# A change to a kernel

A Trainium2 kernel in raw Bass. Each change is traced through the code before it is run; then its result is given, and at the end why.

## The inputs

From the reference program:

~~~python
D_MODEL = 1024
BATCH = 1
SEQ = 512
DEPTH = 2
N_MIXERS = 2
N_GDN_LAYERS = (DEPTH + N_MIXERS - 1) // N_MIXERS
N_MLA_LAYERS = DEPTH // N_MIXERS
GDN_HEADS = 8
GDN_HEAD_DIM = 128
GDN_KEY_DIM = GDN_HEADS * GDN_HEAD_DIM
GDN_VALUE_DIM = GDN_HEADS * GDN_HEAD_DIM
GDN_CONV = 4
GDN_CHUNK = 64
GDN_IN = 2 * GDN_KEY_DIM + 2 * GDN_VALUE_DIM + 2 * GDN_HEADS
MLA_HEADS = 8
MLA_NOPE = 128
MLA_ROPE = 64
MLA_V = 128
MLA_Q_RANK = 384
MLA_KV_RANK = 256
MLA_IN = MLA_Q_RANK + MLA_KV_RANK + MLA_ROPE
ROPE_THETA = 10000.0
Q_BLOCK = 128
D_FF = ((8 * D_MODEL + 3 * 256 - 1) // (3 * 256)) * 256
N_MOD = 6
EPS = 1e-6
DEPTH_2 = 1
RET_HEADS = 4
RET_QK_DIM = 128
RET_V_DIM = 256
RET_CHUNK = 128
ATTN_Q_HEADS = 16
ATTN_KV_HEADS = 2
ATTN_HEAD_DIM = 64
WINDOW = 128
ATTN_BLOCK = 128
D_FF_2 = -(-8 * D_MODEL // (3 * 256)) * 256
RET_QK = RET_HEADS * RET_QK_DIM
RET_V = RET_HEADS * RET_V_DIM
ATTN_Q = ATTN_Q_HEADS * ATTN_HEAD_DIM
ATTN_KV = ATTN_KV_HEADS * ATTN_HEAD_DIM
def setup_inputs(seed=0):
    out = dict(first_inputs(seed))
    for name, value in second_inputs(seed + 1).items():
        if name != "x":
            out[name + "_2"] = value
    return out
def setup_inputs(seed=0):
    import zlib
    import numpy as np
    out = dict(_drawn_inputs(seed))
    spreads = {}
    factors = {'gdn_norm_g': 3.941,
     'mla_q_norm_g': 8.0,
     'mla_kv_norm_g': 7.739,
     'ln1_g_2': 3.765,
     'b_in_2': 2.796,
     'ret_norm_g_2': 8.0,
     'attn_sinks_2': 64.0,
     'ln2_g_2': 12.15,
     'lnf_g_2': 7.718}
    for name, (base, spread) in spreads.items():
        noise = np.random.default_rng([zlib.crc32(name.encode()), seed]).standard_normal(out[name].shape)
        drawn = base * np.exp(spread * noise) if base else spread * noise
        out[name] = __import__('jax').numpy.asarray(drawn.astype(out[name].dtype))
    for name, factor in factors.items():
        out[name] = (out[name] * factor).astype(out[name].dtype)
    return out
~~~

## The kernel

This version passes the check below. Parts that the changes do not touch are left out, as marked.

~~~python
import numpy as np
import concourse.bass as bass
from concourse import mybir
from contextlib import ExitStack
P = 128
DM, T, NT = 1024, 512, 4
KC = DM // P
SLAB = 2048
EPS = 1e-6
DFF = 2816
FA, FB = 16, 6
GH = 8
N_AB, N_GDN, N_OUT = 1, 16, 4
N_GUA, N_DNA, N_GUB, N_DNB = FA, KC, FB, KC // 2
N_FFN = N_GUA + N_DNA + N_GUB + N_DNB
N_MIN, N_MLA = 3, 16
# ... lines 17 to 21 left out
G_MIN = G_FFN0 + N_FFN
G_MLA = G_MIN + N_MIN
G_MOUT = G_MLA + N_MLA
# ... lines 25 to 37 left out
V = {}
def _vec(name, n, at=[0]):
    V[name] = at[0]
# ... lines 41 to 45 left out
NV = sum((8, 96, 16, 16, 96, 1, 1, 1, 3, 2, 8, 8, 42, 8, 8, 8, 16, 1, 4, 2, 1, 4))
C_ID, C_ONE, C_NEG, C_CAUS = 0, 128, 256, 384
# ... lines 48 to 50 left out
        self.eng, self.sem, self.base, self.at, self.i, self.per = eng, sem, 0, 0, None, 0
    def enter(self, i, per):
        self.i, self.per, self.at = i, per, 0
    def leave(self, n):
        assert self.at == self.per, (self.at, self.per)
        self.base, self.at, self.i = self.base + n * self.per, 0, None
    def link(self, ins):
        ins.then_inc(self.sem, 1)
        if self.i is None:
            self.base += 1
            self.eng.wait_ge(self.sem, self.base)
        else:
            self.at += 1
            self.eng.wait_ge(self.sem, self.i * self.per + (self.base + self.at))
class Slab:
    def __init__(self, b, i=None, step=0):
        self.b, self.i, self.step, self.slot = b, i, step, b % 2
    def plus(self, k):
        return self.b + k if self.i is None else self.i * self.step + (self.b + k)
    def prior(self, k=0, times=1):
        n = ((self.b - self.slot) // 2 + k) * times
        return n if self.i is None else self.i * (self.step // 2 * times) + n
    def next(self, k=1):
        return Slab(self.b + k, self.i, self.step)
def at(base, i=None, step=0):
    return base if i is None else i * step + base
def loop(eng, n, body, chain=None, per=0):
    with eng.Fori(0, n) as i:
        if chain:
            chain.enter(i, per)
        body(i)
    if chain:
        chain.leave(n)
def build(nc, slabs, ada, vecs, consts, masks, rope, vbias, pos, xin, out):
    fp32, f32r, i32 = mybir.dt.float32, mybir.dt.float32r, mybir.dt.int32
    ALU, ACT, AX = mybir.AluOpType, mybir.ActivationFunctionType, mybir.AxisListType
    V_, S_, T_ = nc.vector, nc.scalar, nc.tensor
    ctx = ExitStack()
    with ctx:
        def sb(name, shape, dt=fp32, scope=ctx):
            return scope.enter_context(nc.sbuf_tensor(name, shape, dt))
# ... lines 92 to 95 left out
        hi = [sb(f"hi{s}", [P, SLAB], f32r) for s in range(2)]
        lo = [sb(f"lo{s}", [P, SLAB], f32r) for s in range(2)]
        vec = sb("vec", [P, NV])
        cst = sb("cst", [P, NC_])
        ident, ones, neg, caus = (cst[:, c:c + P] for c in (C_ID, C_ONE, C_NEG, C_CAUS))
        mod = sb("mod", [P, 96])
        eps = vec[:, V["eps"]:V["eps"] + 1]
        gsc = sb("gsc", [P, 4 * KC])
        hH = sb("hH", [P, KC, T], f32r)
        hL = sb("hL", [P, KC, T], f32r)
        small = sb("small", [P, 64])
        posi = sb("posi", [P, T], i32)
        swp = sb("swp", [P, 2 * P])
        D = [ctx.enter_context(nc.psum_tensor(f"D{i}", [P, 2, T], fp32)) for i in range(4)]
        first = ExitStack()
# ... lines 111 to 159 left out
        craw = sb("craw", [P, 6, T], scope=mla)
        cH = sb("cH", [P, 5, T], f32r, mla)
        cL = sb("cL", [P, 5, T], f32r, mla)
        mcos = sb("mcos", [P, T], scope=mla)
        msin = sb("msin", [P, T], scope=mla)
        qn = sb("qn", [P, 2, T], scope=mla)
        qr0 = sb("qr0", [P, T], scope=mla)
        qr = sb("qr", [P, T], scope=mla)
        kn = sb("kn", [P, 2, T], scope=mla)
        vt = sb("vt", [P, NT, 2 * P], scope=mla)
        pr = sb("pr", [P, 2, T], scope=mla)
        pT = sb("pT", [P, 2, T], scope=mla)
        krp = sb("krp", [P, T], scope=mla)
        nsq = sb("nsq", [P, 2, T], scope=mla)
        ntm = sb("ntm", [P, 2, T], scope=mla)
        mrs = sb("mrs", [P, T], scope=mla)
# ... lines 176 to 199 left out
        hi_ready, lo_ready, slab_done = sem("hi_ready"), sem("lo_ready"), sem("slab_done")
        bank_free = [sem("bank_free0"), sem("bank_free1")]
# ... lines 202 to 207 left out
        hh_ready, h_ready = sem("hh_ready"), sem("h_ready")
# ... lines 209 to 213 left out
        def product(pe, s, kc, nt, H, L, between={}):
# ... lines 215 to 240 left out
        def h_batch(pe, hb):
            return lambda k: pe.wait_ge(h_ready, KC * hb + k + 1)
        def product_t(pe, s, kc, H, L, width=2 * P, between={}):
# ... lines 244 to 256 left out
        def split_hi(act, s, n=SLAB):
            act.wait_ge(slab_in[s.slot], s.prior(1, 16))
            if s.i is not None or s.b > 2:
                act.wait_ge(slab_done, s.plus(-1))
            S_.activation(hi[s.slot][:, 0:n], raw[s.slot][:, 0:n], ACT.Copy).then_inc(hi_ready, 1)
        def split_lo(dve, s, n=SLAB):
            dve.wait_ge(hi_ready, s.plus(1))
            V_.tensor_tensor(lo[s.slot][:, 0:n], raw[s.slot][:, 0:n], hi[s.slot][:, 0:n],
                             ALU.subtract).then_inc(lo_ready, 1)
# ... lines 266 to 275 left out
            def body(i):
                for j in range(2):
                    ada_chunks(pool, chain, Slab(ADA0 + j, i, 2))
# ... lines 279 to 325 left out
        def x_squares_act(act):
            for j, c in enumerate((0, 2, 6)):
                act.wait_ge(*((xb_in, 16) if c >= 4 else (xa_in, 16)))
                S_.activation(xsq[:, 2 * j:2 * j + 2, :], x[:, c:c + 2, :], ACT.Square,
                              scale=DM ** -0.5).then_inc(xsq_ready, 1)
# ... lines 331 to 407 left out
        def norm_pe(pe, n, nsq, chunks=range(KC)):
# ... lines 409 to 421 left out
        def norm_act(act, n, nrs, ntm, shift, to_h=True, then=None):
# ... lines 423 to 437 left out
        def norm_dve(dve, n, hb, nrs, ntm, gain, shift, then=None):
# ... lines 439 to 460 left out
        def to_h_dve(dve, hb, src):
            for c in range(KC):
                dve.wait_ge(hh_ready, KC * hb + c + 1)
                V_.tensor_tensor(hL[:, c, :], src[:, c, :], hH[:, c, :], ALU.subtract).then_inc(h_ready, 1)
# ... lines 465 to 469 left out
            def body(i):
                for j in range(2):
                    split_hi(act, Slab(base + j + 2, i, 2))
            loop(act, n // 2, body)
        def add_dve(dve, base, n, nt, gate):
            def body(i):
                for j in range(2):
                    s = Slab(base + j, i, 2)
                    dve.wait_ge(slab_done, s.plus(1))
                    for m in range(nt):
                        last = add_chunk(s, m, at(nt * j + m, i, 2 * nt), gate)
# ... lines 481 to 492 stand in the diff
            for m in range(2):
                pe.wait_ge(fsq_ready, KC * f + KC - 1 + m)
                last = T_.matmul(D[2][:, 0, :], ones, sg[:, m, :], start=False, stop=(m == 1))
            last.then_inc(fss_ready, 1)
        def final_act(act, base, f):
            for j in range(N_OUT):
# ... lines 499 to 505 left out
                S_.activation(to[:, 0, :], x[:, 2 * j, :], ACT.Square, scale=DM ** -0.5).then_inc(fsq_ready, 1)
                act.wait_ge(bank_free[s.slot], s.prior(1))
                S_.activation(to[:, 1, :], x[:, 2 * j + 1, :], ACT.Square, scale=DM ** -0.5).then_inc(fsq_ready, 1)
# ... lines 509 to 531 left out
        PAIR = 4
# ... lines 533 to 589 left out
        def rates_dve_2(dve, chain):
            L = chain.link
# ... lines 592 to 857 left out
        def gdn_dve(dve, chain):
            L = chain.link
# ... lines 860 to 895 left out
                V_.tensor_tensor(ks[:], ks[:], (fs if x else xi)[:], ALU.mult).then_inc(gg["kn"], 1)
# ... lines 897 to 977 left out
                def queries():
                    w("eg_in", 32 * (p + 1))
                    L(V_.tensor_copy(egl[:], qd[:].rearrange("p m (t n) -> p m t n", t=NT)[:, :, :, P - 1]))
                    w("qn", p + 1)
                    V_.tensor_tensor(qd[:], qs[p % 2][:], qd[:], ALU.mult).then_inc(gg["qdd"], 1)
# ... lines 983 to 1082 left out
            def fill(n):
                for _ in range(n):
                    next(ahead)
# ... lines 1086 to 1116 left out
                def turn(lv, m, to):
                    for b in heads[m]:
                        last = T_.transpose(blk(to, b), blk(xi if lv else zi, b), ident)
                    last.then_inc(gg["xt"], 1)
                def scores():
                    w("qn", p + 1)
                    if p:
                        w("osq", 4 * p)
                    for b in range(2 * NT):
                        last = T_.matmul(blk(D[2], b), blk(ks, b), blk(qp, b), start=True, stop=True)
                    last.then_inc(gg["qk"], 1)
# ... lines 1128 to 1260 left out
        def linear_pe(pe, base, n, kc, nt, H, L, ready, ada_base=None):
            per = 2 if ada_base is None else 4
            def body(i):
                for j in range(per):
                    s = Slab(base + j + (per if i is not None else 0), i, per)
                    if i is None and j == 0:
                        product_first(pe, s, kc, nt, H, L, ready)
                    else:
                        product(pe, s, kc, nt, H, L)
                    if per == 4:
                        ada_pe(pe, Slab(ada_base + j + (4 if i is not None else 0), i, 4), 1)
            body(None)
            loop(pe, n // per - 1, body)
        def ffn_pe(pe, base, f, hb, n, ada_base=None):
# ... lines 1275 to 1282 left out
                def body(i):
                    s = Slab(base, i, 2)
                    act.wait_ge(slab_done, s.plus(1))
                    S_.activation(sg[:], D[s.slot][:], ACT.Silu).then_inc(bank_free[s.slot], 1)
                    split_hi(act, s.next(2))
                    u = s.next()
                    act.wait_ge(bank_free[u.slot], u.prior(1))
                    S_.activation(aH[:, bass.ds(at(0, i, 2), 2), :], af[:], ACT.Copy).then_inc(aH_ready, 1)
                    split_hi(act, u.next(2))
# ... lines 1292 to 1297 left out
        def ffn_dve(dve, base, f, gate):
            for part, (ng, nd) in enumerate(((N_GUA, N_DNA), (N_GUB, N_DNB))):
                def body(i):
# ... lines 1301 to 1303 left out
                    dve.wait_ge(slab_done, u.plus(1))
                    dve.wait_ge(bank_free[s.slot], s.prior(1))
                    V_.tensor_tensor(af[:], sg[:], D[u.slot][:], ALU.mult).then_inc(bank_free[u.slot], 1)
                    dve.wait_ge(aH_ready, at(11 * f + part * FA // 2 + 1, i, 1))
                    two = bass.ds(at(0, i, 2), 2)
                    V_.tensor_tensor(aL[:, two, :], af[:], aH[:, two, :], ALU.subtract).then_inc(aL_ready, 1)
                    split_lo(dve, u.next(2))
                loop(dve, ng // 2, body)
                if nd == N_DNA:
                    add_dve(dve, base + ng, nd, 1, gate)
                else:
# ... lines 1315 to 1321 stand in the diff
        C1, C2 = 6.28125, 0.0019350051879882812
        C3 = 2 * np.pi - C1 - C2
        csq = (qn[:, 0], qn[:, 1], kn[:, 0], kn[:, 1], pT[:, 0])
        def angles_dve(dve, chain):
            L = chain.link
            dve.wait_ge(tab_in, 32)
            L(V_.tensor_copy(qr0[:], posi[:]))
            L(V_.tensor_scalar(qr0[:], qr0[:], vec[:, V["freq"]:V["freq"] + 1], None, ALU.mult))
            for dst, turn in ((msin, 0.0), (mcos, 0.25)):
                L(V_.tensor_scalar(qr[:], qr0[:], float(0.5 / np.pi), turn, ALU.mult, ALU.add))
                L(V_.tensor_scalar(qr[:], qr[:], MAGIC, None, ALU.add))
                L(V_.tensor_scalar(qr[:], qr[:], -MAGIC, None, ALU.add))
                L(V_.scalar_tensor_tensor(out=dst[:], in0=qr[:], scalar=-C1, in1=qr0[:], op0=ALU.mult, op1=ALU.add))
                L(V_.scalar_tensor_tensor(out=dst[:], in0=qr[:], scalar=-C2, in1=dst[:], op0=ALU.mult, op1=ALU.add))
                L(V_.scalar_tensor_tensor(out=dst[:], in0=qr[:], scalar=-C3, in1=dst[:], op0=ALU.mult, op1=ALU.add))
# ... lines 1337 to 1521 stand in the diff
        b_col = lambda o, i=None, step=0: vec[:, bass.ds(at(V["b_in"] + o, i, step), 1)]
        pairs = lambda ap: ap.unsqueeze(1).to_broadcast([P, 2, T])
# ... lines 1524 to 1527 left out
        def ret_pe(pe):
            def body(i):
                for m in range(2):
                    w = lambda n, k=1, per=1: pe.wait_ge(rs_[n], at(m * per + k, i, 2 * per))
                    s = Slab(G_RET + HS * m, i, 2 * HS)
                    def swap():
                        pe.wait_ge(bank_free[s.slot], s.prior(1))
                        for e in range(2):
                            last = T_.matmul(D[2][:, e, :], swp[:, P:2 * P], qk[:, e, :], start=True, stop=True)
                        last.then_inc(rs_["sw"], 1)
# ... lines 1538 to 1603 left out
        def ret_dve(dve, chain):
            def body(i):
                L = chain.link
                for m in range(2):
# ... lines 1608 to 1653 left out
                    two = bass.ds(at(2 * m, i, 4), 2)
                    V_.tensor_tensor(rL[:, two, :], ry[:], rH[:, two, :], ALU.subtract).then_inc(rs_["L"], 1)
            loop(dve, 2, body, chain, 4)
        def merge_pe(pe, base, H, L):
            def body(i):
                product(pe, Slab(base + 1, i, 2), KC, 2, H, L)
                product(pe, Slab(base + 2, i, 2), KC, 2, hH, hL)
# ... lines 1661 to 1663 left out
            def body(i):
                s = Slab(base, i, 2)
                u = s.next()
                act.wait_ge(slab_done, s.plus(1))
                for m in range(2):
                    last = S_.activation(qk[:, m, :], D[s.slot][:, m, :], ACT.Sigmoid, bias=b_col(bias0 + m, i, 2))
                last.then_inc(bank_free[s.slot], 1)
                split_hi(act, u.next())
                act.wait_ge(bank_free[u.slot], u.prior(1))
                split_hi(act, u.next(2))
            loop(act, N_OUT, body)
        def merge_dve(dve, chain, base, add):
            def body(i):
# ... lines 1677 to 1681 left out
                two = mg[:, bass.ds(at(0, i, 2), 2), :]
# ... lines 1683 to 1746 left out
                    def turn(v):
                        w("pn", v + 1, AU)
                        if v:
                            w("pt", v, AU)
                        for b in range(NT):
                            for k in range(2):
                                last = T_.transpose(four(D[2])[:, b, k * P:k * P + P],
                                                    four(prb[v % 2])[:, b, k * P:k * P + P], ident)
                        last.then_inc(as_["tr"], 1)
# ... lines 1756 to 1784 left out
        def swa_act(act):
            def body(i):
                for j in range(2):
# ... lines 1788 to 1795 left out
                    def exps(v):
# ... lines 1797 to 1800 left out
                        for b in range(NT):
                            S_.activation(four(prb[k])[:, b, :], four(sco[k])[:, b, :], ACT.Exp,
                                          bias=amx[k][:, b:b + 1], accum_out=asum[k][:, b:b + 1])
# ... lines 1804 to 1816 left out
        def swa_dve(dve, chain):
            def body(i):
                L = chain.link
# ... lines 1820 to 1822 left out
                for j in range(2):
# ... lines 1824 to 1830 left out
                    def maxima(v):
# ... lines 1832 to 1845 left out
                        two = lambda t_: t_.rearrange("p (h e) -> p h e", h=2)
# ... lines 1847 to 1865 left out
                    two = bass.ds(at(2 * j, i, 4), 2)
                    V_.tensor_tensor(rL[:, two, :], D[s.slot][:], rH[:, two, :], ALU.subtract).then_inc(as_["L"], 1)
# ... lines 1868 to 1875 left out
        def _(sp):
# ... lines 1877 to 1929 left out
                def body(i):
                    k = 0
                    for j in range(per):
                        load_slab(sp, Slab(g + j, i, per))
                        for _ in range(ada_per[j]):
                            load_ada(sp, Slab(a + k, i, sum(ada_per)))
                            k += 1
                loop(sp, n, body)
            def alone(g, n):
                def body(i):
                    for j in range(2):
                        load_slab(sp, Slab(g + j, i, 2))
# ... lines 1942 to 1958 left out
        def _(pe):
# ... lines 1960 to 1973 left out
            gdn_pe(pe)
            final_pe(pe, G_GOUT, KC, hH, hL, h_batch(pe, 1), 0)
# ... lines 1976 to 1982 stand in the diff
            merge_pe(pe, G_GR, rH, rL)
            kv_pe(pe)
# ... lines 1985 to 1989 left out
        def _(pool):
            chain = Chain(pool, pool_chain)
            pool.wait_ge(cact_ready, 1)
            pool.wait_ge(gg["kn"], 1)
            ada_pool(pool, chain)
        @block.scalar
        def _(act):
            act.wait_ge(vec_in, 16)
            S_.activation(cact[:], vec[:, V["c"]:V["c"] + KC], ACT.Silu).then_inc(cact_ready, 1)
            S_.activation(small[0:GH, 0:1], vec[0:GH, V["a_log"]:V["a_log"] + 1], ACT.Exp).then_inc(gg["row"], 1)
            act.wait_ge(pad_ready, 1)
            S_.activation(cpad[:, :, 0], vec[:, V["c"]:V["c"] + KC], ACT.Silu).then_inc(pad_ready, 1)
# ... lines 2002 to 2005 left out
            for g in range(4):
                if g >= 2:
                    first_act(act, g)
                for c in (2 * g, 2 * g + 1):
                    act.wait_ge(xg_ready, c + 1)
                    S_.activation(hH[:, c, :], xnt[:, c % 2, :], ACT.Identity,
                                  bias=mod[:, c:c + 1]).then_inc(hh_ready, 1)
# ... lines 2013 to 2018 left out
            split_hi(act, Slab(G_GOUT + 1))
            final_act(act, G_GOUT, 0)
            norm_act(act, 1, nrs[:], af, col(mod, MD(0, 3)), then=G_FFN0 + 1)
# ... lines 2022 to 2028 stand in the diff
            ffn_act(act, G_FFN1, 1, 3)
            norm_act(act, 4, nrs[:], None, None, to_h=False)
# ... lines 2031 to 2046 left out
        def _(dve):
# ... lines 2048 to 2064 left out
            dve.wait_ge(mod_ready, 2)
            gain_cols(chain, 2, "mix_g", 1, 1)
# ... lines 2067 to 2073 stand in the diff
            ffn_dve(dve, G_FFN1, 1, gate_col(1, 5))
            norm_x_dve(dve, 4, nrs[:], col(vec, V["fin_g"]))
            norm_dve(dve, 5, 6, rst[:].rearrange("p a n -> p (a n)"), rsq, col(vec, V["ln1"]), zero, G_RET + 1)
# ... lines 2077 to 2176 left out
def _rope_tables():
# ... lines 2178 to 2181 left out
    for half in (64, 32):
        inv = (np.float32(10000.0) ** (-np.arange(half, dtype=np.float32) / np.float32(half))).astype(np.float32)
        ang = (t[None] * inv[j % half][:, None]).astype(np.float64)
# ... lines 2185 to 2217 left out
~~~

## The check

Each version is built for the chip and then run in the instruction-level simulator with its race detector on. The run must end, and the outputs must be finite and agree with the reference within bounds. A version can fail by a data race, a semaphore race, a deadlock, NaN or inf, wrong values, a read of memory that it has not written, or a refusal by the build. The simulator fills memory that was never written with NaN and refuses most reads of bytes that still belong to an earlier tile. The race detector takes semaphore waits and drains, with what follows from them, as order. Queue order serves between TensorE's matmuls and transposes, except in the row-tile case below; on another engine it does not order a compute instruction's write after an earlier compute instruction's read, whatever the distance. It also counts as data races, when nothing orders them, two engines on one PSUM bank and 32-partition quadrant, reads included; two matmuls from different row tiles of one tiling mode into one bank and quadrant; and two Pool instructions in which different Q7 cores both read or both write the same 16 partitions, the cores being counted from each operand's start partition. A wait on an engine's compute instruction covers its earlier compute instructions. Most reads of SBUF or PSUM bytes last written under another tensor's name are refused, padding included.

## Change 1, to the kernel above

~~~diff
--- before.py
+++ after.py
@@ -481,12 +481,12 @@
                     last.then_inc(bank_free[s.slot], 1)
                     split_lo(dve, s.next(2))
             loop(dve, n // 2, body)
-        def final_pe(pe, base, kc, H, L, ready, f):
+        def final_pe(pe, base, kc, H, L, ready, f, begun=False):
             for j in range(N_OUT):
                 s = Slab(base + j)
-                if j == 0:
+                if j == 0 and not begun:
                     product_first(pe, s, kc, 2, H, L, ready)
-                else:
+                elif j:
                     product(pe, s, kc, 2, H, L)
             pe.wait_ge(fold_ready, 3 * f + 3)
             T_.matmul(D[2][:, 0, :], ones, af[:, 0, :], start=True, stop=False)
@@ -1315,7 +1315,7 @@
                     final_dve(dve, base + ng, gate, 2 * f + 1)
                 base += ng + nd
         ms = {n: sem("m_" + n) for n in ("ang", "trig", "sq", "ss", "rs", "cn", "cH", "cL", "ksw", "kr", "sw", "qr", "sc",
-                                         "mx", "ex", "pn", "tr", "pt", "pv")}
+                                         "mx", "ex", "pn", "tr", "pt", "pv", "half_done", "half_free", "c4")}
         MS = (128 + 64) ** -0.5
         MAGIC = 12582912.0
         PI = float(np.float32(np.pi)) - 2.4e-7
@@ -1337,185 +1337,386 @@
                 L(V_.tensor_scalar(dst[:], dst[:], 2 * np.pi * turn, PI, ALU.add, ALU.min))
                 V_.tensor_scalar(dst[:], dst[:], -PI, None, ALU.max).then_inc(ms["ang"], 1)
         def mla_in_pe(pe):
+            def q_squares():
+                for c in range(3):
+                    pe.wait_ge(ms["sq"], c + 1)
+                    last = T_.matmul(D[2][:, 0, :], ones, csq[c], start=(c == 0), stop=(c == 2))
+                last.then_inc(ms["ss"], 1)
             product_first(pe, Slab(G_MIN), KC, 2, hH, hL, h_batch(pe, 3))
-            for j in range(1, N_MIN):
-                product(pe, Slab(G_MIN + j), KC, 2, hH, hL)
-            for c in range(5):
+            product(pe, Slab(G_MIN + 1), KC, 2, hH, hL)
+            product(pe, Slab(G_MIN + 2), KC, 2, hH, hL, {5: q_squares})
+        def kv_squares_pe(pe):
+            for c in (3, 4):
                 pe.wait_ge(ms["sq"], c + 1)
-                last = T_.matmul(D[2][:, c // 3, :], ones, csq[c], start=(c in (0, 3)), stop=(c in (2, 4)))
+                last = T_.matmul(D[2][:, 1, :], ones, csq[c], start=(c == 3), stop=(c == 4))
             last.then_inc(ms["ss"], 1)
+        def key_swap_pe(pe):
             pe.wait_ge(tab_in, 32)
+            pe.wait_ge(bank_free[Slab(G_MIN + 2).slot], Slab(G_MIN + 2).prior(1))
             T_.matmul(D[3][:, 0, :], swp[:, 0:P], craw[:, 5, :], start=True, stop=True).then_inc(ms["ksw"], 1)
-            pe.wait_ge(ms["cL"], 5)
         def mla_in_act(act):
-            for j in range(N_MIN):
+            def squares(chunks):
+                for c in chunks:
+                    S_.activation(csq[c], craw[:, c, :], ACT.Square,
+                                  scale=(3 if c < 3 else 2) ** -0.5 * P ** -0.5).then_inc(ms["sq"], 1)
+            def scale_of(x):
+                act.wait_ge(ms["ss"], x + 1)
+                S_.activation(pr[:, x, :], D[2][:, x, :], ACT.Ln, bias=eps).then_inc(ms["rs"], 1)
+                act.wait_ge(ms["rs"], 2 * x + 1)
+                S_.activation(pr[:, x, :], pr[:, x, :], ACT.Exp, scale=-0.5).then_inc(ms["rs"], 1)
+            def halves(chunks):
+                for c in chunks:
+                    act.wait_ge(ms["cn"], c + 1)
+                    S_.activation(cH[:, c, :], craw[:, c, :], ACT.Copy).then_inc(ms["cH"], 1)
+            for j in range(2):
                 s = Slab(G_MIN + j)
                 act.wait_ge(slab_done, s.plus(1))
                 S_.activation(craw[:, 2 * j:2 * j + 2], D[s.slot][:], ACT.Copy).then_inc(bank_free[s.slot], 1)
-                if j + 2 <= N_MIN:
-                    split_hi(act, s.next(2))
-            for j in range(N_MIN):
-                s = Slab(G_MIN + j)
                 act.wait_ge(bank_free[s.slot], s.prior(1))
-            for c in range(5):
-                S_.activation(csq[c], craw[:, c, :], ACT.Square,
-                              scale=(3 if c < 3 else 2) ** -0.5 * P ** -0.5).then_inc(ms["sq"], 1)
-            act.wait_ge(ms["ss"], 1)
-            S_.activation(pr[:], D[2][:], ACT.Ln, bias=eps).then_inc(ms["rs"], 1)
-            act.wait_ge(ms["rs"], 1)
-            S_.activation(pr[:], pr[:], ACT.Exp, scale=-0.5).then_inc(ms["rs"], 1)
-            for c in range(5):
-                act.wait_ge(ms["cn"], c + 1)
-                S_.activation(cH[:, c, :], craw[:, c, :], ACT.Copy).then_inc(ms["cH"], 1)
-            act.wait_ge(ms["ang"], 2)
-            S_.activation(mcos[:], mcos[:], ACT.Sin).then_inc(ms["trig"], 1)
-            S_.activation(msin[:], msin[:], ACT.Sin, scale=vec[:, V["freq"] + 1:V["freq"] + 2]).then_inc(ms["trig"], 1)
+                squares((2 * j, 2 * j + 1))
+                split_hi(act, s.next(2), SLAB if j == 0 else Q_W)
+                if j == 0:
+                    act.wait_ge(ms["ang"], 2)
+                    S_.activation(mcos[:], mcos[:], ACT.Sin).then_inc(ms["trig"], 1)
+                    S_.activation(msin[:], msin[:], ACT.Sin, scale=vec[:, V["freq"] + 1:V["freq"] + 2]).then_inc(ms["trig"], 1)
+                    S_.preload_act_table_set("natural_log_exp_and_others")
+            scale_of(0)
+            halves(range(3))
+            s = Slab(G_MIN + 2)
+            act.wait_ge(slab_done, s.plus(1))
+            S_.activation(craw[:, 4, :], D[s.slot][:, 0, :], ACT.Copy).then_inc(ms["c4"], 1)
+            S_.activation(craw[:, 5, :], D[s.slot][:, 1, :], ACT.Copy).then_inc(bank_free[s.slot], 1)
+            act.wait_ge(ms["c4"], 1)
+            squares((4,))
+            split_hi(act, s.next(2), QR_W)
+            scale_of(1)
+            halves((3, 4))
         def mla_in_dve(dve, chain):
-            for j in range(2, N_MIN + 1):
-                split_lo(dve, Slab(G_MIN + j))
-            angles_dve(dve, chain)
-            dve.wait_ge(ms["rs"], 2)
             gain = [vec[:, V["q_g"] + c:V["q_g"] + c + 1] for c in range(3)]
             gain += [vec[:, V["kv_g"] + c:V["kv_g"] + c + 1] for c in range(2)]
-            for c in range(5):
-                V_.scalar_tensor_tensor(out=craw[:, c, :], in0=craw[:, c, :], scalar=gain[c], in1=pr[:, c // 3, :],
-                                        op0=ALU.mult, op1=ALU.mult).then_inc(ms["cn"], 1)
-            for c in range(5):
-                dve.wait_ge(ms["cH"], c + 1)
-                V_.tensor_tensor(cL[:, c, :], craw[:, c, :], cH[:, c, :], ALU.subtract).then_inc(ms["cL"], 1)
-            dve.wait_ge(ms["trig"], 2)
-            dve.wait_ge(ms["ksw"], 1)
-            chain.link(V_.tensor_tensor(krp[:], craw[:, 5, :], mcos[:], ALU.mult))
-            chain.link(V_.tensor_tensor(qr0[:], D[3][:, 0, :], msin[:], ALU.mult))
-            V_.tensor_tensor(krp[:], krp[:], qr0[:], ALU.add).then_inc(ms["kr"], 1)
+            def normed(chunks):
+                dve.wait_ge(ms["rs"], 2 if chunks[0] == 0 else 4)
+                for c in chunks:
+                    V_.scalar_tensor_tensor(out=craw[:, c, :], in0=craw[:, c, :], scalar=gain[c], in1=pr[:, c // 3, :],
+                                            op0=ALU.mult, op1=ALU.mult).then_inc(ms["cn"], 1)
+                for c in chunks:
+                    dve.wait_ge(ms["cH"], c + 1)
+                    V_.tensor_tensor(cL[:, c, :], craw[:, c, :], cH[:, c, :], ALU.subtract).then_inc(ms["cL"], 1)
+            angles_dve(dve, chain)
+            split_lo(dve, Slab(G_MIN + 2))
+            split_lo(dve, Slab(G_MLA), Q_W)
+            normed((0, 1, 2))
+            split_lo(dve, Slab(G_MLA + 1), QR_W)
+            normed((3, 4))
         U = 2 * NT
-        KV_W = 4 * P
+        UALL = U * GH // 2
+        Q_W, QR_W, KV_W = 6 * P, 3 * P, 4 * P
         mxs, sums = small[:, 8:8 + U], small[:, 16:16 + U]
+        qns, kns, vts = (qn, ntm), (kn, craw[:, 0:2]), (vt, craw[:, 2:4].rearrange("p a (b n) -> p (a b) n", b=2))
+        qrs = (qr[:], craw[:, 4, :])
+        def mla_slab(p, k):
+            return Slab(G_MLA + PAIR * p + k)
+        def out_of(eng, p, k):
+            s = mla_slab(p, k)
+            eng.wait_ge(bank_free[s.slot], s.prior(1))
         def mla_pe(pe, hb):
-            def q_product(s, between={}):
-                product(pe, s, 3, 2, cH[:, 0:3], cL[:, 0:3], between)
-            def body(p, last_pair=False):
-                w = lambda n, k, per: pe.wait_ge(ms[n], at(k, p, per))
-                s = Slab(G_MLA, p, PAIR)
-                product(pe, s.next(1), 3, 1, cH[:, 0:3], cL[:, 0:3])
-                product(pe, s.next(2), 2, 2, cH[:, 3:5], cL[:, 3:5])
-                pe.wait_ge(bank_free[s.next(1).slot], s.next(1).prior(1))
-                T_.matmul(D[2][:, 0, :], swp[:, 0:P], qr0[:], start=True, stop=True).then_inc(ms["sw"], 1)
-                product_t(pe, s.next(3), 2, cH[:, 3:5], cL[:, 3:5])
-                for k in (2, 3):
-                    pe.wait_ge(bank_free[s.next(k).slot], s.next(k).prior(1))
-                pe.wait_ge(ms["kr"], 1)
-                w("qr", 1, 1)
-                def steps(*us):
-                    for u in us:
-                        if u < U:
-                            m, b = divmod(u, NT)
-                            n = (b + 1) * P
-                            if u >= 2:
-                                w("ex", u - 1, U)
-                            o = D[2][:, u % 2, 0:n]
-                            T_.matmul(o, qn[:, m, b * P:b * P + P], kn[:, m, 0:n], start=True, stop=False)
-                            T_.matmul(o, qr[64 * m:64 * m + 64, b * P:b * P + P], krp[64 * m:64 * m + 64, 0:n],
-                                      start=False, stop=True).then_inc(ms["sc"], 1)
-                        if 2 <= u < U + 2:
-                            v = u - 2
-                            w("pn", v + 1, U)
-                            if v >= 2:
-                                w("pt", v - 1, U)
-                            for j in range(v % NT + 1):
-                                last = T_.transpose(D[3][:, v % 2, j * P:j * P + P], pr[:, v % 2, j * P:j * P + P],
-                                                    ident)
-                            last.then_inc(ms["tr"], 1)
-                        if u >= 3:
-                            v = u - 3
-                            m, b = divmod(v, NT)
-                            w("pt", v + 1, U)
-                            for j in range(b + 1):
-                                last = T_.matmul(D[1][:, m, b * P:b * P + P], vt[:, j, m * P:m * P + P],
-                                                 pT[:, v % 2, j * P:j * P + P], start=(j == 0), stop=(j == b))
-                            last.then_inc(ms["pv"], 1)
-                if last_pair:
-                    steps(*range(U))
+            w = lambda n, k: pe.wait_ge(ms[n], k)
+            def triple(s, c, o, Hc, Lc, first, end):
+                T_.matmul(o, lo[s.slot][:, c], Hc, start=first, stop=False)
+                T_.matmul(o, hi[s.slot][:, c], Lc, start=False, stop=False)
+                return T_.matmul(o, hi[s.slot][:, c], Hc, start=False, stop=end)
+            def latent(s, m, nt, chunks, done):
+                n = len(chunks)
+                for k, ch in enumerate(chunks):
+                    c = slice((k * nt + m) * P, (k * nt + m + 1) * P)
+                    o = D[0][:, m, :]
+                    last = triple(s, c, o, cH[:, ch, :], cL[:, ch, :], k == 0, k == n - 1)
+                    if k == n - 1:
+                        last.then_inc(done, 1)
+                    yield
+            def token_half(s, half, done):
+                for t in (2 * half, 2 * half + 1):
+                    o = D[0][:, half, (t % 2) * 2 * P:(t % 2) * 2 * P + 2 * P]
+                    tok = slice(t * P, (t + 1) * P)
+                    for k in range(2):
+                        c = slice(k * 2 * P, (k + 1) * 2 * P)
+                        T_.matmul(o, cL[:, 3 + k, tok], hi[s.slot][:, c], start=(k == 0), stop=False)
+                        T_.matmul(o, cH[:, 3 + k, tok], lo[s.slot][:, c], start=False, stop=False)
+                        last = T_.matmul(o, cH[:, 3 + k, tok], hi[s.slot][:, c], start=False, stop=(k == 1))
+                    if t % 2:
+                        last.then_inc(done, 1)
+                    yield
+            def mla_steps():
+                for p in range(GH // 2):
+                    q, r, k, v = (mla_slab(p, j) for j in range(PAIR))
+                    pe.wait_ge(lo_ready, q.plus(1))
+                    if p == 0:
+                        w("cL", 3)
+                        pe.wait_ge(bank_free[Slab(G_MIN + 1).slot], Slab(G_MIN + 1).prior(1))
+                    else:
+                        w("half_free", 3 * p)
+                    yield from latent(q, 0, 2, range(3), ms["half_done"])
+                    if p:
+                        out_of(pe, p - 1, 3)
+                    yield from latent(q, 1, 2, range(3), slab_done)
+                    pe.wait_ge(lo_ready, r.plus(1))
+                    w("half_free", 3 * p + 1)
+                    yield from latent(r, 0, 1, range(3), slab_done)
+                    out_of(pe, p, 0)
+                    out_of(pe, p, 1)
+                    T_.matmul(D[0][:, 1, :], swp[:, 0:P], qr0[:], start=True, stop=True).then_inc(ms["sw"], 1)
+                    yield
+                    pe.wait_ge(lo_ready, k.plus(1))
+                    if p == 0:
+                        w("cL", 5)
+                    yield from latent(k, 0, 2, (3, 4), ms["half_done"])
+                    w("qr", p + 1)
+                    yield from latent(k, 1, 2, (3, 4), slab_done)
+                    pe.wait_ge(lo_ready, v.plus(1))
+                    w("half_free", 3 * p + 2)
+                    yield from token_half(v, 0, ms["half_done"])
+                    out_of(pe, p, 2)
+                    yield from token_half(v, 1, slab_done)
+                s = Slab(G_MOUT)
+                pe.wait_ge(lo_ready, s.plus(1))
+                w("half_free", 3 * GH // 2)
+                out_of(pe, GH // 2 - 1, 3)
+                for k in range(KC):
+                    pe.wait_ge(h_ready, KC * hb + k + 1)
+                    for m in range(2):
+                        c = slice((k * 2 + m) * P, (k * 2 + m + 1) * P)
+                        last = triple(s, c, D[0][:, m, :], hH[:, k, :], hL[:, k, :], k == 0, k == KC - 1)
+                        if k == KC - 1 and m:
+                            last.then_inc(slab_done, 1)
+                        yield
+            ahead = mla_steps()
+            def fill(n):
+                for _ in range(n):
+                    next(ahead)
+            def scores(g):
+                p, u = divmod(g, U)
+                m, b = divmod(u, NT)
+                if g >= 2:
+                    w("ex", g - 1)
+                if g == 0:
+                    w("kr", 1)
+                if u == 0:
+                    w("qr", p + 1)
+                    out_of(pe, p, 0)
+                    w("half_free", 3 * p + 2)
+                if u == NT:
+                    out_of(pe, p, 2)
+                n = (b + 1) * P
+                o = D[2][:, g % 2, 0:n]
+                half = slice(64 * m, 64 * m + 64)
+                T_.matmul(o, qns[p % 2][:, m, b * P:b * P + P], kns[p % 2][:, m, 0:n], start=True, stop=False)
+                T_.matmul(o, qrs[p % 2][half, b * P:b * P + P], krp[half, 0:n], start=False,
+                          stop=True).then_inc(ms["sc"], 1)
+            def turn(g):
+                w("pn", g + 1)
+                if g >= 2:
+                    w("pt", g - 1)
+                for j in range(g % NT + 1):
+                    last = T_.transpose(D[3][:, g % 2, j * P:j * P + P], pr[:, g % 2, j * P:j * P + P], ident)
+                last.then_inc(ms["tr"], 1)
+            def values(g):
+                p, u = divmod(g, U)
+                m, b = divmod(u, NT)
+                w("pt", g + 1)
+                if u == 0:
+                    w("half_free", 3 * p + 3)
+                    out_of(pe, p, 3)
+                if b == 0:
+                    if p:
+                        pe.wait_ge(h_ready, KC * hb + 2 * (p - 1) + m + 1)
+                    else:
+                        pe.wait_ge(bank_free[1], Slab(G_MIN + 2).prior(1))
+                for j in range(b + 1):
+                    last = T_.matmul(D[1][:, m, b * P:b * P + P], vts[p % 2][:, j, m * P:m * P + P],
+                                     pT[:, g % 2, j * P:j * P + P], start=(j == 0), stop=(j == b))
+                last.then_inc(ms["pv"], 1)
+            fill(6)
+            kv_squares_pe(pe)
+            fill(3)
+            key_swap_pe(pe)
+            fill(9)
+            for g in range(UALL):
+                p, u = divmod(g, U)
+                more = (3, 3, 3, 1, 2, 2, 2, 2)[u] if p + 1 < GH // 2 else (0, 2, 2, 2, 2, 2, 2, 0)[u]
+                scores(g)
+                fill(0 if u == 3 else more - more // 2)
+                if g >= 2:
+                    turn(g - 2)
+                fill(more if u == 3 else more // 2)
+                if g >= 3:
+                    values(g - 3)
+            turn(UALL - 2)
+            values(UALL - 3)
+            turn(UALL - 1)
+            fill(1)
+            values(UALL - 2)
+            fill(1)
+            values(UALL - 1)
+            fill(2)
+        def mla_act(act):
+            w = lambda n, k: act.wait_ge(ms[n], k)
+            def queries(p, m):
+                if m == 0:
+                    w("half_done", 3 * p + 1)
                 else:
-                    steps(0, 1, 2)
-                    q_product(s.next(PAIR), {k: lambda u=k + 3: steps(u) for k in range(5)})
-                steps(U, U + 1, U + 2)
-                pe.wait_ge(h_ready, at(KC * hb + 2, p, 2))
-            q_product(Slab(G_MLA))
-            loop(pe, GH // 2 - 1, body)
-            body(GH // 2 - 1, True)
-        def mla_act(act):
-            def body(p):
-                w = lambda n, k, per: act.wait_ge(ms[n], at(k, p, per))
-                for k in range(PAIR):
-                    s = Slab(G_MLA + k, p, PAIR)
-                    if k == 2:
-                        split_hi(act, s.next(2))
-                        continue
-                    act.wait_ge(slab_done, s.plus(1))
-                    if k == 0:
-                        last = S_.activation(qn[:], D[s.slot][:], ACT.Copy)
-                    elif k == 1:
-                        last = S_.activation(qr0[:], D[s.slot][:, 0, :], ACT.Copy)
-                    else:
-                        last = S_.activation(vt[:].rearrange("p t n -> p (t n)"),
-                                             D[s.slot].rearrange("p a n -> p (a n)"), ACT.Copy)
-                    last.then_inc(bank_free[s.slot], 1)
-                    split_hi(act, s.next(2), KV_W if k < 2 else SLAB)
-                for u in range(U + 1):
-                    if u < U:
-                        n = (u % NT + 1) * P
-                        w("mx", u + 1, U)
-                        if u >= 2:
-                            w("tr", u - 1, U)
-                        S_.activation(pr[:, u % 2, 0:n], D[2][:, u % 2, 0:n], ACT.Exp, bias=mxs[:, u:u + 1], scale=MS,
-                                      accum_out=sums[:, u:u + 1]).then_inc(ms["ex"], 1)
-                    if u >= 1:
-                        v = u - 1
-                        n = (v % NT + 1) * P
-                        w("tr", v + 1, U)
-                        if v >= 2:
-                            w("pv", v - 1, U)
-                        S_.activation(pT[:, v % 2, 0:n], D[3][:, v % 2, 0:n], ACT.Copy).then_inc(ms["pt"], 1)
-                w("pv", U, U)
-                S_.activation(hH[:, bass.ds(at(0, p, 2), 2), :], D[1][:], ACT.Copy).then_inc(hh_ready, 2)
-            loop(act, GH // 2, body)
+                    act.wait_ge(slab_done, mla_slab(p, 0).plus(1))
+                S_.activation(qns[p % 2][:, m, :], D[0][:, m, :], ACT.Copy).then_inc(
+                    bank_free[mla_slab(p, 0).slot] if m else ms["half_free"], 1)
+            def rope_raw(p):
+                act.wait_ge(slab_done, mla_slab(p, 1).plus(1))
+                if p:
+                    w("qr", p)
+                S_.activation(qr0[:], D[0][:, 0, :], ACT.Copy).then_inc(bank_free[mla_slab(p, 1).slot], 1)
+            def values_in(p, half):
+                if half == 0:
+                    w("half_done", 3 * p + 3)
+                else:
+                    act.wait_ge(slab_done, mla_slab(p, 3).plus(1))
+                if p >= 2:
+                    w("pv", U * (p - 1))
+                S_.activation(vts[p % 2][:, 2 * half:2 * half + 2, :].rearrange("p t n -> p (t n)"), D[0][:, half, :],
+                              ACT.Copy).then_inc(bank_free[mla_slab(p, 3).slot] if half else ms["half_free"], 1)
+            def heads_out(p, m):
+                w("pv", U * p + NT * m + NT)
+                S_.activation(hH[:, 2 * p + m, :], D[1][:, m, :], ACT.Copy).then_inc(hh_ready, 1)
+            def next_hi(p, k):
+                last_pair = p == GH // 2
+                split_hi(act, mla_slab(p, k), SLAB if last_pair else (Q_W, QR_W, KV_W, KV_W)[k])
+            def exp(g):
+                n = (g % NT + 1) * P
+                u = g % U
+                w("mx", g + 1)
+                if g >= 2:
+                    w("tr", g - 1)
+                S_.activation(pr[:, g % 2, 0:n], D[2][:, g % 2, 0:n], ACT.Exp, bias=mxs[:, u:u + 1], scale=MS,
+                              accum_out=sums[:, u:u + 1]).then_inc(ms["ex"], 1)
+            def turned(g):
+                n = (g % NT + 1) * P
+                w("tr", g + 1)
+                if g >= 2:
+                    w("pv", g - 1)
+                S_.activation(pT[:, g % 2, 0:n], D[3][:, g % 2, 0:n], ACT.Copy).then_inc(ms["pt"], 1)
+            queries(0, 0)
+            queries(0, 1)
+            next_hi(0, 2)
+            rope_raw(0)
+            next_hi(0, 3)
+            values_in(0, 0)
+            next_hi(1, 0)
+            values_in(0, 1)
+            next_hi(1, 1)
+            for g in range(UALL):
+                p, u = divmod(g, U)
+                n = p + 1
+                more = n < GH // 2
+                exp(g)
+                if u == 0 and p:
+                    values_in(p, 1)
+                    next_hi(n, 1)
+                if u == 1 and more:
+                    queries(n, 0)
+                if u == 2 and more:
+                    queries(n, 1)
+                    next_hi(n, 2)
+                if u == 7 and more:
+                    values_in(n, 0)
+                if g >= 1:
+                    turned(g - 1)
+                if u == 2 and more:
+                    rope_raw(n)
+                if u == 3:
+                    if more:
+                        next_hi(n, 3)
+                    if p:
+                        heads_out(p - 1, 1)
+                if u == 6 and more:
+                    next_hi(n + 1, 0)
+                if u == 7:
+                    heads_out(p, 0)
+            turned(UALL - 1)
+            heads_out(GH // 2 - 1, 1)
         def mla_dve(dve, chain, hb):
-            def body(p):
-                L = chain.link
-                w = lambda n, k, per: dve.wait_ge(ms[n], at(k, p, per))
-                for k in range(PAIR):
-                    s = Slab(G_MLA + k, p, PAIR)
-                    if k == 2:
-                        dve.wait_ge(slab_done, s.plus(1))
-                        V_.tensor_copy(kn[:], D[s.slot][:]).then_inc(bank_free[s.slot], 1)
-                    if k < 2:
-                        split_lo(dve, s.next(2), KV_W)
-                w("sw", 1, 1)
-                V_.tensor_tensor(qr[:], qr0[:], mcos[:], ALU.mult)
-                L(V_.tensor_tensor(craw[:, 5, :], D[2][:, 0, :], msin[:], ALU.mult))
-                V_.tensor_tensor(qr[:], qr[:], craw[:, 5, :], ALU.add).then_inc(ms["qr"], 1)
-                for u in range(U + 1):
-                    if u < U:
-                        b = u % NT
-                        w("sc", u + 1, U)
-                        dg = D[2][:, u % 2, b * P:b * P + P]
-                        L(V_.tensor_tensor(dg, dg, caus, ALU.add))
-                        L(V_.reduce_max(mxs[:, u:u + 1], D[2][:, u % 2, 0:(b + 1) * P], AX.X))
-                        V_.tensor_scalar(mxs[:, u:u + 1], mxs[:, u:u + 1], -MS, None, ALU.mult).then_inc(ms["mx"], 1)
-                    if u in (1, 5):
-                        split_lo(dve, Slab(G_MLA + PAIR + u // 5, p, PAIR))
-                    if u >= 1:
-                        v = u - 1
-                        n = (v % NT + 1) * P
-                        w("ex", v + 1, U)
-                        L(V_.reciprocal(sums[:, v:v + 1], sums[:, v:v + 1]))
-                        V_.tensor_scalar(pr[:, v % 2, 0:n], pr[:, v % 2, 0:n], sums[:, v:v + 1], None,
-                                         ALU.mult).then_inc(ms["pn"], 1)
-                dve.wait_ge(hh_ready, at(KC * hb + 2, p, 2))
-                two = bass.ds(at(0, p, 2), 2)
-                V_.tensor_tensor(hL[:, two, :], D[1][:], hH[:, two, :], ALU.subtract).then_inc(h_ready, 2)
-            loop(dve, GH // 2, body, chain, 1 + 3 * U)
+            L = chain.link
+            w = lambda n, k: dve.wait_ge(ms[n], k)
+            def next_lo(p, k):
+                last_pair = p == GH // 2
+                split_lo(dve, mla_slab(p, k), SLAB if last_pair else (Q_W, QR_W, KV_W, KV_W)[k])
+            def queries_turned(p):
+                w("sw", p + 1)
+                out_of(dve, p, 1)
+                r = qrs[p % 2]
+                V_.tensor_tensor(r, qr0[:], mcos[:], ALU.mult)
+                L(V_.tensor_tensor(craw[:, 5, :], D[0][:, 1, :], msin[:], ALU.mult))
+                V_.tensor_tensor(r, r, craw[:, 5, :], ALU.add).then_inc(ms["qr"], 1)
+            def keys_in(p, m):
+                if m == 0:
+                    w("half_done", 3 * p + 2)
+                else:
+                    dve.wait_ge(slab_done, mla_slab(p, 2).plus(1))
+                V_.tensor_copy(kns[p % 2][:, m, :], D[0][:, m, :]).then_inc(
+                    bank_free[mla_slab(p, 2).slot] if m else ms["half_free"], 1)
+            def heads_rest(p, m):
+                dve.wait_ge(hh_ready, KC * hb + 2 * p + m + 1)
+                V_.tensor_tensor(hL[:, 2 * p + m, :], D[1][:, m, :], hH[:, 2 * p + m, :],
+                                 ALU.subtract).then_inc(h_ready, 1)
+            def maxima(g):
+                u = g % U
+                b = g % NT
+                w("sc", g + 1)
+                dg = D[2][:, g % 2, b * P:b * P + P]
+                L(V_.tensor_tensor(dg, dg, caus, ALU.add))
+                L(V_.reduce_max(mxs[:, u:u + 1], D[2][:, g % 2, 0:(b + 1) * P], AX.X))
+                V_.tensor_scalar(mxs[:, u:u + 1], mxs[:, u:u + 1], -MS, None, ALU.mult).then_inc(ms["mx"], 1)
+            def norms(g):
+                u = g % U
+                n = (g % NT + 1) * P
+                w("ex", g + 1)
+                L(V_.reciprocal(sums[:, u:u + 1], sums[:, u:u + 1]))
+                V_.tensor_scalar(pr[:, g % 2, 0:n], pr[:, g % 2, 0:n], sums[:, u:u + 1], None,
+                                 ALU.mult).then_inc(ms["pn"], 1)
+            next_lo(0, 2)
+            w("trig", 2)
+            w("ksw", 1)
+            L(V_.tensor_tensor(krp[:], craw[:, 5, :], mcos[:], ALU.mult))
+            L(V_.tensor_tensor(mrs[:], D[3][:, 0, :], msin[:], ALU.mult))
+            V_.tensor_tensor(krp[:], krp[:], mrs[:], ALU.add).then_inc(ms["kr"], 1)
+            queries_turned(0)
+            next_lo(0, 3)
+            keys_in(0, 0)
+            keys_in(0, 1)
+            next_lo(1, 0)
+            next_lo(1, 1)
+            for g in range(UALL):
+                p, u = divmod(g, U)
+                n = p + 1
+                more = n < GH // 2
+                maxima(g)
+                if g >= 1:
+                    norms(g - 1)
+                if u == 0 and p:
+                    next_lo(n, 1)
+                if u == 2 and more:
+                    next_lo(n, 2)
+                if u == 3:
+                    if more:
+                        queries_turned(n)
+                        next_lo(n, 3)
+                    if p:
+                        heads_rest(p - 1, 1)
+                if u == 5 and more:
+                    keys_in(n, 0)
+                if u == 6 and more:
+                    keys_in(n, 1)
+                    next_lo(n + 1, 0)
+                if u == 7:
+                    heads_rest(p, 0)
+            norms(UALL - 1)
+            heads_rest(GH // 2 - 1, 1)
         rs_ = {n: sem("r_" + n) for n in ("sw", "rot", "kt", "sc", "a", "ds", "st", "y", "yc", "mu", "c", "sq", "var",
                                           "rs", "o", "H", "L")}
         HS = 3
@@ -1976,7 +2177,7 @@
             ffn_pe(pe, G_FFN0, 0, 2, 1, ADA0 + GH // 2 * ADA_P)
             mla_in_pe(pe)
             mla_pe(pe, 4)
-            final_pe(pe, G_MOUT, KC, hH, hL, h_batch(pe, 4), 2)
+            final_pe(pe, G_MOUT, KC, hH, hL, h_batch(pe, 4), 2, True)
             ffn_pe(pe, G_FFN1, 1, 5, 3)
             norm_pe(pe, 5, ry)
             ret_pe(pe)
@@ -2022,7 +2223,6 @@
             ffn_act(act, G_FFN0, 0, 1)
             norm_act(act, 2, mrs[:], ntm, col(mod, MD(1, 0)), then=G_MIN + 1)
             mla_in_act(act)
-            split_hi(act, Slab(G_MLA + 1))
             mla_act(act)
             final_act(act, G_MOUT, 2)
             norm_act(act, 3, nrs[:], af, col(mod, MD(1, 3)), then=G_FFN1 + 1)
@@ -2067,7 +2267,6 @@
             gain_cols(chain, 3, "ffn_g", 1, 4)
             norm_dve(dve, 2, 3, mrs[:], ntm, col(gsc, 2 * KC), col(mod, MD(1, 0)), G_MIN + 1)
             mla_in_dve(dve, chain)
-            split_lo(dve, Slab(G_MLA + 1))
             mla_dve(dve, chain, 4)
             final_dve(dve, G_MOUT, gate_col(1, 2), 2)
             norm_dve(dve, 3, 5, nrs[:], af, col(gsc, 3 * KC), col(mod, MD(1, 3)), G_FFN1 + 1)
~~~

### Trace

1. Hunks in order.
- `final_pe` gains `begun`; with it, slab `j == 0` is skipped.
- `ms` gains `half_done`, `half_free`, `c4`.
- `mla_in_*`: the q and kv statistics split (D[2][:,0], D[2][:,1]); squares, angles and Sin move earlier; `mrs` becomes scratch; split widths become Q_W and QR_W.
- `mla_pe/act/dve`: rolled pair loops become one unrolled run over g = 0..31. All projections go to D[0], with a `fill` generator between score steps. `qns`, `kns`, `vts`, `qrs` alternate with `ntm` and `craw[:, 0:2]`, `[2:4]`, `4`.
- Call sites: `final_pe(..., True)`, and the separate splits of G_MLA+1 go.

2. Slab numbers. The literal `bank_free[1]` beside `Slab(G_MIN + 2)` needs G_MIN odd. From the counts (1+16+4+34), G_MIN = 55, assuming the unseen lines only add them up. Then G_MLA = 58 and G_MOUT = 74.
- ACT splits: 57, 58, 59 in `mla_in_act`; 60 to 63 in the prologue; 64 (u=2), 65 (u=3), 66 (u=6), 67 (p=1, u=0), and so on; 74 at p=2, u=6; 75 at p=3, u=0.
- DVE has the same order, with 57, 58, 59 in `mla_in_dve`.
- Each slab appears once and the old version also ended at 75, so removing the two call-site splits is balanced.
- Widths: q 3·2·128 = 768, rope 384, kv 512. These match the columns that `latent` and `token_half` read. The inner layout of `product` is left out.

3. Input stage: does ACT's wait on `ang` 2 hang?
- DVE runs `angles_dve` right after its norm, needing only `tab_in`, whose loads are unseen. PE slab 56 needs lo 56, split earlier.
- ACT j=1 squares chunks 2 and 3 before PE's `q_squares` needs `sq` 3, inside slab 57.
- ACT then waits `ss` 1; DVE follows with `rs` 2, `cn`, `cL` 3.
- PE's `fill(6)` needs cL 3 and lo 58, both available before ACT copies slab 57. `kv_squares_pe` waits `sq` 5, given after that copy. `scale_of(1)` follows, then `halves((3, 4))`, then `queries(0, 0)`, which frees the half for rope's `half_free` 1. DVE splits 59 before `normed((3, 4))`. The chain closes without a cycle.

4. Scratch overlap. `csq` is qn0, qn1, kn0, kn1, pT0. qn is overwritten by ACT after `half_done` 1, behind `q_squares` on PE. kn is overwritten by DVE after `half_done` 2, behind `kv_squares_pe`. The skill page on TensorE says matmuls complete in program order, so both waits cover those reads. `mrs` was read by the norm; DVE writes it after `ksw`, which depends on h_ready and later PE work.

5. D[0] halves, pair p.
- q0 writes bank 0 after `half_free` 3p (p=0: bank_free of slab 56); q1 writes bank 1 after `out_of(p-1, 3)`.
- r writes bank 0 after 3p+1. The swap writes bank 1 after `out_of(p, 0)` and `out_of(p, 1)`, the latter also covering qr0.
- k0 writes bank 0 behind the same wait; k1 writes bank 1 after `qr` p+1, which follows DVE's read of the swap.
- v0 waits 3p+2; v1 waits `out_of(p, 2)`.
Every rewrite waits for that bank's reader. In `token_half`, the second start clears bits only, as the PSUM page says, and the first token group is already finished.

6. Can different increments meet one `half_free` wait? ACT gives 3p+1, DVE 3p+2, ACT 3p+3. PE waits for each before the matmuls that lead to the next. In bank_free[0], ACT's q increment is awaited at the swap, before k, so DVE's k increment is ordered after it; the next q follows PE's `out_of(p, 2)`. Slot 1 is ACT throughout.

7. Generator count. A pair has 6+3+1+4+4 = 18 yields. The prologue gives 6+3+9 = 18, and each row (3,3,3,1,2,2,2,2) sums to 18. G_MOUT has 16; the last row gives 12, the tail 1+1+2. Nothing raises StopIteration.

8. Schedule for p=0, n=1: running totals 3, 6, 9, 10, 12, 14, 16, 18.
- u=2: r needs `half_free` 4, from ACT's `queries(1, 0)` at u=1, placed before `turned(0)`, which itself needs PE's `turn(0)` at u=2. This is safe.
- u=3: the swap needs `rope_raw(1)`, after ACT's `turned(1)`, hence `tr` 2. PE has `fill(0)`, `turn(1)`, then `fill(1)`, so the order is right.
- u=3 on DVE: `next_lo(1, 3)` waits for ACT's split after `turned(2)`, from PE iteration 4. PE's k step before `turn(2)` needs only lo 64 (u=2), and `norms(2)` precedes. It closes.
- u=5: k1 needs `qr` 2 from DVE u=3. u=6: v0 needs `half_free` 5, `keys_in` at u=5. u=7: v1 needs `keys_in(1, 1)` at u=6, placed before `next_lo`.

9. Middle boundary, g=8. Scores need `qr` 2, q out and `half_free` 5: present. Its q0 fill needs `half_free` 6, from `values_in(1, 0)`, which ACT runs at u=7 before `turned(6)`; `turned(6)` waits for `turn(6)`, after that fill. At g=9, q1 needs `values_in(1, 1)`, run before `turned(7)`. Both hold. DVE's `heads_rest(0, 0)` waits on ACT after `turned(6)`, with `norms(6)` already issued.

10. Alternating buffers. `queries(n)` at u=1 overwrites pair n-2's queries; its `exp(g)` depends on later scores. `keys_in` is behind `sc` likewise. `values_in` waits `pv` 8(p-1), all of pair p-2. craw 0 to 4 are last read for `cL` 5, which PE awaited before k of pair 0, so `half_done` and `sw` cover reuse. `craw[:, 2:4]` merges evenly: 512 = 2·256.

11. Softmax ring. `scores(g)` waits `ex` g-1; `exp(g)` waits `tr` g-1; `turn(g)` waits `pt` g-1; `turned(g)` waits `pv` g-1. Each is the previous user of the two-deep buffer. `mxs` and `sums` columns recur after eight steps, behind `ex` and `mx` respectively. D[1] restarts only after `h_ready` for head (p-1, m), or slab 57's bank_free for p=0.

12. Tail. Fills use heads 0 to 5 by u=6; head 5 comes from DVE at p=3, u=3. Head 6 needs `heads_rest(3, 0)`, after `turned(30)` with `pv` 29, given at PE iteration 31: available. `norms(31)` follows it and releases `turn(31)`. Head 7 follows `values(31)`. Slab 75 then writes D[1], last read by `heads_rest(3, 1)`; PE has awaited `h_ready` for all eight heads. `hh_ready` and `h_ready` still total eight.

13. Legality. `S_.preload_act_table_set` is a new printed name that the Trainium skill does not describe; whether other unseen lines use it is unknown. Only table content is at stake. Unlooped `chain.link` totals 4+64+32 = 100, the old 4·25.

14. Weighing. No fault was found. The riskiest access is slab 75's write to D[1] and the swap bank's reuse by k1, closed by `pe.wait_ge(h_ready, KC * hb + k + 1)` and `w("qr", p + 1)`. What remains is unseen: the table loads, the `product` layout and the preload call. The forecast is a pass.

Verdict before the run: it passes the check (chance of passing: 83 in 100).

### Result

The version passed the check.

## Why change 1 passed

A near version deadlocked:

~~~text
DeadlockException: Deadlock detected!
simulate(): machine quiescent with 21 timeline(s) still parked — deadlock:
  core 0 I-11829: parked on SemWait { wait: SyncWait { sync_type: semaphore, id: 110, ant_name: Some("hi_ready"), wait_mode: sem_ge_imm, wait_value: Some(66), wait_reg: None }, receive_overhead_ns: 7 }
  core 0 I-13347: parked on SemWait { wait: SyncWait { sync_type: semaphore, id: 96, ant_name: Some("barrier_Pool_Activation_PE_DVE_SP_gather"), wait_mode: sem_ge_imm, wait_value: Some(4), wait_reg: None }, receive_overhead_ns: 8 }
[cut]
~~~

From that version to this one (the hunks that bear on the fault; one other is left out):

~~~diff
--- before.py
+++ after.py
@@ -1543,10 +1543,10 @@
             for g in range(UALL):
                 p, u = divmod(g, U)
-                more = (3, 3, 2, 1, 3, 3, 3, 0)[u] if p + 1 < GH // 2 else (2, 2, 2, 1, 2, 2, 1, 0)[u]
+                more = (3, 3, 3, 1, 2, 2, 2, 2)[u] if p + 1 < GH // 2 else (0, 2, 2, 2, 2, 2, 2, 0)[u]
                 scores(g)
-                fill(more - more // 2)
+                fill(0 if u == 3 else more - more // 2)
                 if g >= 2:
                     turn(g - 2)
-                fill(more // 2)
+                fill(more if u == 3 else more // 2)
                 if g >= 3:
                     values(g - 3)
@@ -1621,21 +1624,19 @@
                     queries(n, 1)
                     next_hi(n, 2)
+                if u == 7 and more:
+                    values_in(n, 0)
                 if g >= 1:
                     turned(g - 1)
+                if u == 2 and more:
+                    rope_raw(n)
                 if u == 3:
+                    if more:
+                        next_hi(n, 3)
                     if p:
                         heads_out(p - 1, 1)
-                    if more:
-                        rope_raw(n)
-                        next_hi(n, 3)
-                if u == 5 and more:
+                if u == 6 and more:
                     next_hi(n + 1, 0)
-                if u == 6 and more:
-                    values_in(n, 0)
                 if u == 7:
                     heads_out(p, 0)
-                    if more:
-                        values_in(n, 1)
-                        next_hi(n + 1, 1)
             turned(UALL - 1)
             heads_out(GH // 2 - 1, 1)
@@ -1698,21 +1699,21 @@
                 if g >= 1:
                     norms(g - 1)
+                if u == 0 and p:
+                    next_lo(n, 1)
                 if u == 2 and more:
                     next_lo(n, 2)
                 if u == 3:
+                    if more:
+                        queries_turned(n)
+                        next_lo(n, 3)
                     if p:
                         heads_rest(p - 1, 1)
-                    if more:
-                        next_lo(n, 3)
-                if u == 4 and more:
-                    queries_turned(n)
+                if u == 5 and more:
                     keys_in(n, 0)
-                if u == 5 and more:
+                if u == 6 and more:
                     keys_in(n, 1)
                     next_lo(n + 1, 0)
                 if u == 7:
                     heads_rest(p, 0)
-                    if more:
-                        next_lo(n + 1, 1)
             norms(UALL - 1)
             heads_rest(GH // 2 - 1, 1)
~~~

The weakest point is the rope swap of pair 1, tenth of the 18 `mla_steps` of a pair. Its `out_of(pe, p, 1)` waits for ACT's `rope_raw(1)`, and ACT and PE each run in program order.

In the passing version the fills total 3, 6, 9 by u=2, so r is complete there. ACT runs `rope_raw(n)` at u=2, behind `turned(1)`, which waits `tr` 2. In PE iteration 3, `fill(0 if u == 3 else more - more // 2)` issues nothing before `turn(1)`, which gives `tr` 2; the swap is issued after it.

The near version's fills total 3, 6, 8, 9, so the swap was first in iteration 4's `fill(2)`, before `turn(2)`. ACT ran `rope_raw(1)` at u=3, after `turned(2)`, which waits `tr` 3 from that same `turn(2)`: a cycle of PE and ACT.

The message fits. `hi_ready` 66 is `split_lo` of slab 65 = 58 + 7 = `mla_slab(1, 3)`, likely DVE's `next_lo(1, 3)`. Its `next_hi(1, 3)` stands behind `rope_raw(1)`, so DVE is a victim; the PE and ACT waits are not in the printed lines. The new DVE order also puts `queries_turned(n)` before `next_lo(n, 3)`. The rule, that a wait must not stand ahead of the instruction that releases it, comes from the code.

The trace in hindsight. The forecast was right. Step 8 decided it: at u=3 it sets `rope_raw(1)` after `turned(1)`, hence `tr` 2, and PE's `fill(0)`, `turn(1)`, `fill(1)`. That is the place where the near version stuck. Step 14 named other accesses as riskiest, slab 75's write to D[1] and the swap bank's reuse, though its lines close them. Step 13's count is short: `mla_dve` also links the two `krp` instructions, which makes 102; the old code had those two in `mla_in_dve`, so the totals still agree and nothing rested on it. Step 2 took G_MIN = 55 from the printed counts with lines left out; `hi_ready` 66 = 58 + 7 + 1 agrees with it. Step 13's open doubt about `preload_act_table_set` is settled for the simulator by the pass, as are step 3's unseen `tab_in` loads; nothing is settled about the chip.

To carry over. When projection steps are threaded between softmax steps on several in-order engines, check for each added wait that its releasing instruction is not queued behind something that needs a later instruction of the waiting engine, counting the generator's steps per iteration.
